# A change to a kernel

A Trainium2 kernel in raw Bass. Each change is traced through the code before it is run; then its result is given, and at the end why.

## The inputs

From the reference program:

~~~python
D_MODEL = 1024
BATCH = 1
SEQ = 1024
DEPTH = 1
D_MIX = D_MODEL
D_SGU = D_MIX // 2
SGU_GROUPS = 4
SGU_GROUP_DIM = D_SGU // SGU_GROUPS
CHUNK = 128
N_HEADS = 8
HEAD_DIM = (D_MIX - D_SGU) // N_HEADS
N_KV_HEADS = 2
GQA_GROUP = N_HEADS // N_KV_HEADS
ROT_DIM = HEAD_DIM // 4
ROPE_THETA = 500000.0
IDX_HEADS = 8
IDX_DIM = 64
TOPK_MAX = 256
Q_BLOCK = 128
D_FF = 4 * D_MODEL
EPS = 1e-6
COL_SIZES = (D_SGU, D_SGU,
             N_HEADS * HEAD_DIM,
             N_KV_HEADS * HEAD_DIM,
             N_KV_HEADS * HEAD_DIM,
             IDX_HEADS * IDX_DIM,
             IDX_DIM,
             IDX_HEADS)
D_IN = sum(COL_SIZES)
_first_inputs = first_inputs
_narrow_inputs = first_inputs
RWKV_WIDTH = D_MODEL // 2
RWKV_HEAD = 64
RWKV_HEADS = RWKV_WIDTH // RWKV_HEAD
DECAY_LORA = 64
AAA_LORA = 64
GATE_LORA = 128
LNX_EPS = 64e-5
DECAY_SCALE = math.exp(-0.5)
SSM_WIDTH = D_MODEL // 2
SSM_GROUP = 16
SSM_GROUPS = SSM_WIDTH // SSM_GROUP
SSM_STATE = 64
def setup_inputs(seed=0):
    out = dict(first_inputs(seed))
    for name, value in second_inputs(seed + 1).items():
        if name != "x":
            out[name + "_2"] = value
    return out
def setup_inputs(seed=0):
    import zlib
    import numpy as np
    out = dict(_drawn_inputs(seed))
    spreads = {}
    factors = {}
    for name, (base, spread) in spreads.items():
        noise = np.random.default_rng([zlib.crc32(name.encode()), seed]).standard_normal(out[name].shape)
        drawn = base * np.exp(spread * noise) if base else spread * noise
        out[name] = __import__('jax').numpy.asarray(drawn.astype(out[name].dtype))
    for name, factor in factors.items():
        out[name] = (out[name] * factor).astype(out[name].dtype)
    return out
~~~

## The kernel

This version passes the check below. Parts that the changes do not touch are left out, as marked.

~~~python
from contextlib import ExitStack, nullcontext
import numpy as np
import concourse.bass as bass
from concourse import mybir
P = 128
S = 1024
D = 1024
HALF = 512
KT = D // P
NT = S // P
D_SGU = 512
HEADS = 8
# ... lines 13 to 50 left out
CONSTS = [
    ("ident", 128), ("ones", 128), ("head_ones", 128), ("rope_swap", 128), ("t_ge_s", 128),
# ... lines 53 to 61 left out
        self.sem = nc.alloc_semaphore(name) if ctx is None else ctx.enter_context(nc.semaphore(name))
# ... lines 63 to 67 left out
        self.sem, self.of, self.base, self.every = of.sem, of, base, every
    def at(self, count):
        return self.of.n + self.base + self.every * count
class Core:
    def __init__(self, nc, ctx, dram):
# ... lines 73 to 75 left out
        self.psum = ctx.enter_context(nc.psum_tensor("psum", [P, 8, HALF], F32))
# ... lines 77 to 91 left out
        self.sq_ready = self.flag("square_ready")
# ... lines 93 to 100 left out
        self.pool_done = self.flag("pool_done")
# ... lines 102 to 125 left out
    def stay_busy(self, pe, bank, times):
        for _ in range(times):
            pe.matmul(self.psum[:, bank, 0:P], self.const("ident"), self.const("ident"), start=True, stop=True)
# ... lines 129 to 135 left out
    def const(self, name):
        at, n = CONST_AT[name]
        return self.consts[:, at:at + n]
# ... lines 139 to 145 left out
    def wait(self, n=None):
# ... lines 147 to 151 left out
    sem, value = chain
# ... lines 153 to 169 left out
def rms_norm(nc, K, ctx, src, tiles, out, gain, bias=None, add=None, size=None, eps="eps",
             side=None, store=None):
    size = size or tiles * P
    with ExitStack() as ctx:
        sq = K.sbuf(ctx, "squares", [P, 2, S])
# ... lines 175 to 178 left out
        sq0, used0, root0, scale0, scaled0 = (K.sq_ready.n, K.sq_used.n, K.root_ready.n,
                                              K.scale_ready.n, K.scaled.n)
        with nc.Block(no_gpsimd_drain=True) as block:
# ... lines 182 to 195 left out
            def _(act):
                for p in range(pairs):
                    if p >= 2:
                        act.wait_ge(K.sq_used.sem, used0 + p - 1)
                    act.activation(sq[:, p % 2, :], src[:, 2 * p, :], ACT.Square).then_inc(K.sq_ready.sem, 1)
# ... lines 201 to 211 left out
            def _(pe):
                for p in range(pairs):
                    pe.wait_ge(K.pair_summed.sem, pair0 + p + 1)
                    for h in range(2):
                        mm = pe.matmul(K.psum[:, 4 + h, :], K.const("ones"),
# ... lines 217 to 220 left out
            def _(dve):
                for p in range(pairs):
# ... lines 223 to 227 left out
                    dve.wait_ge(K.sq_ready.sem, sq0 + p + 1)
# ... lines 229 to 244 left out
    K.sq_ready.n += pairs
# ... lines 246 to 277 left out
def opening(nc, K, x, of, cos, sin, room, w_val):
# ... lines 279 to 281 left out
    psum = K.psum
    with ExitStack() as ctx:
# ... lines 284 to 299 left out
        sq0, sq_used0, root0, dve0, act0, pe0 = (f.n for f in (K.sq_ready, K.sq_used, K.root_ready, K.dve_done,
                                                               K.act_done, K.pe_done))
        _, after = K.turn_of_ring()
# ... lines 303 to 313 left out
        with nc.Block(no_gpsimd_drain=True) as block:
# ... lines 315 to 337 left out
            def _(pe):
# ... lines 339 to 353 left out
                for t in range(KT):
                    pe.wait_ge(K.sq_ready.sem, sq0 + t + 1)
                    for h in range(2):
                        mm = pe.matmul(psum[:, 4 + h, :], K.const("ones"), sq[:, t % 2, h * HALF:(h + 1) * HALF],
# ... lines 358 to 362 left out
                for t in range(KT):
                    mm = pe.matmul(psum[:, 6, t:t + 1], part[:, t * P:(t + 1) * P], K.const("ones")[:, 0:1],
# ... lines 365 to 369 left out
                add_to_row(K.const("ones")[:, 0:1], second, False, True)
                for t in range(KT):
                    if t % 4 == 0:
                        pe.wait_ge(row_kept.sem, row_kept.n + t // 4 + 1)
                    mm = pe.matmul(psum[:, 7, t:t + 1], row[:, t * P:(t + 1) * P], K.const("ones")[0:1, 0:1],
# ... lines 375 to 378 left out
            def _(dve):
# ... lines 380 to 397 left out
                c(dve.tensor_scalar(turns[:, P:2 * P], K.const("rope_swap"), 1.0, None, op0=ALU.mult, op1=ALU.add,
                                    accum_out=other_sign[:]))
                c(dve.tensor_tensor(out=other_sign[:], in0=other_sign[:], in1=K.col("inv_freq"), op=ALU.mult))
                dve.tensor_copy(rows_again.rearrange("p (a i) -> p a i", i=16),
                                K.const("ident")[0:16, 0:16].unsqueeze(1).broadcast_to([16, 8, 16])).then_inc(rows_ready, 1)
# ... lines 403 to 429 left out
            def _(act):
# ... lines 431 to 438 left out
                for t in range(KT):
# ... lines 440 to 442 left out
                    act.activation(sq[:, t % 2, :], x[:, t, :], ACT.Square).then_inc(K.sq_ready.sem, 1)
# ... lines 444 to 458 left out
        for f, many in tuple((f, 16) for f in landed) + ((K.load_done, 16), (K.slab_used, len(by_pe)), (K.sq_ready, KT),
# ... lines 460 to 486 left out
def rotate_and_score(nc, K, x, parts, rot, cos, sin, packed, score, val, w_idx, w_val, bits):
# ... lines 488 to 490 left out
    psum = K.psum
    used0, loaded0 = K.slab_used.n + RING, [f.n for f in K.slab_loaded]
    ahead, after = K.turn_of_ring()
# ... lines 494 to 500 left out
    with ExitStack() as ctx:
# ... lines 502 to 505 left out
        slots = [score[:, 2 * S:3 * S], score[:, 3 * S:4 * S]] + [rot[:, t, :] for t in (5, 7, 8, 9)]
        SLOTS = len(slots)
        partner = rot[:, 6, :]
# ... lines 509 to 527 left out
        def relu(i):
            return rot[:, N + i % BUFFERS, 0:(steps[i][0] + 1) * P]
        def relus_by(i):
            return 2 * last_unit[i // 2] + i % 2 + 1
        with nc.Block(no_gpsimd_drain=True) as block:
# ... lines 533 to 574 left out
            def _(pe):
                def score_unit(u):
# ... lines 577 to 582 left out
                    for j in range(2):
                        b, h = steps[2 * p + j]
                        rows = slice((h % 2) * HD, (h % 2 + 1) * HD)
                        mm = pe.matmul(dots(u, j), rot[rows, QI + h // 2, b * P:(b + 1) * P], rot[rows, KI, lo:lo + w],
# ... lines 587 to 619 left out
            def _(act):
# ... lines 621 to 639 left out
                for t in range(N):
# ... lines 641 to 648 left out
                    act.activation(rot[:, t, :], two(2 * (t % 2)), ACT.Copy).then_inc(K.acc_free.sem, 1)
# ... lines 650 to 652 left out
            def _(pool):
                def pack(t):
# ... lines 655 to 658 left out
                    for h in range(2):
                        pool.dma_start(packed[at + h * TURN:at + (h + 1) * TURN, :], rot[h * HD:h * HD + TURN, t, :]) \
                            .then_inc(rows_packed, 16)
                def unpack(g):
                    pool.wait_ge(rotated, g + 1)
                    for n, t in enumerate(GROUPS[g]):
                        for h in range(2):
                            at = 2 * TURN * n + h * TURN
                            pool.dma_start(rot[h * HD:h * HD + TURN, t, :], packed[at:at + TURN, :]).then_inc(unpacked.sem, 16)
# ... lines 668 to 775 left out
    K.slab_high.n += N
    K.slab_split.n += N
    K.acc_free.n += N
    K.tile_high.n += KT
    for f, many in ((mod_added, LATER), (unpacked, 32 * sum(len(g) for g in GROUPS)), (values_made, NT), (values_copied, NT)):
        f.n += many
    K.tile_split.n += KT
    for t in range(N):
# ... lines 784 to 790 stand in the diff
def select_and_gate(nc, K, parts, merged, score, bits, rot, rot_operand, found, cos, sin, packed, turn_operands):
    high, low = parts
    zu = merged[:, 0:4, :]
    TILES = len(SCORED)
    NARROW, FOLDS = TILES - 1, 3
    UNFOLDED = (0, 1, 2, 3, 4, 6, 8, 9, 10, 11, 15, 16, 19, 21, 22, 23, 24, 25, 26, 27, 28)
    folded = [i for i in range(31) if i not in UNFOLDED]
    LEFT = (SCORED[NARROW] + 1) * P >> (FOLDS - 1)
    ours, theirs = slice(SIGNED, TILES), slice(0, SIGNED)
    slabs = 2 * RING
    ahead, after = K.turn_of_ring()
    assert ahead
    with ExitStack() as ctx:
# ... lines 804 to 812 left out
        below = K.sbuf(ctx, "below_zero", [P, TILES])
        most, side, grow = (K.sbuf(ctx, n, [P, SIGNED]) for n in ("most_less", "side", "to_next"))
        take, sign, test, top = (ints(n, [P, TILES]) for n in ("bit_taken", "sign_bits", "test_bits", "top_bit"))
        step = ints("step_bits", [P, 31, TILES])
        w = K.sbuf(ctx, "w_spatial", [P, 4, P])
        bias = K.sbuf(ctx, "b_spatial", [P, 4, P])
        ms = K.sbuf(ctx, "mean_squares", [P, NT, 4])
        marks = K.sbuf(ctx, "marks", [P, (SCORED[NARROW] + 1) * P])[:]
# ... lines 821 to 828 stand in the diff
        mod_made = K.shared_flag("mod_added")
        (token_ready, token_gelued, gate_gelued, squared, mean_made, power_set, inverted, normed, mask_made,
         mix_ready, mix_biased, test_made, signs_counted, narrow_folded, rows_packed, rotated) = (K.flag(n).sem for n in (
             "token_ready", "token_gelued", "gate_gelued", "gate_squared", "gate_mean",
             "minus_half_set", "gate_inverted", "gate_normed", "gate_mask_made", "mix_ready", "mix_biased", "test_made",
             "signs_counted", "narrow_folded", "last_rot_rows_packed", "last_rows_rotated"))
        part_rounded, part_split, part_used, late_kept = (K.flag(n).sem for n in (
            "part_rounded", "part_split", "part_used", "late_tile_kept"))
# ... lines 837 to 853 left out
        with nc.Block(no_gpsimd_drain=True) as block:
            @block.sync
            def _(sp):
                sp.dma_start(w[:], K.dram["w_spatial"]).then_inc(K.load_done.sem, 16)
                sp.dma_start(bias[:], K.dram["b_spatial"].broadcast_to([P, 4, P])).then_inc(K.load_done.sem, 16)
                def pack(g, n):
                    t = LATE_GROUPS[g][n]
                    for h in range(2):
                        at, of = (2 * n + h) * TURN, h * HD
                        sp.dma_start(packed[at:at + TURN, :], rot[of:of + TURN, t, :]).then_inc(rows_packed, 16)
                        for u in range(2):
                            sp.dma_start(partner[at + 8 * u:at + 8 * u + 8, :], rot[of + 8 - 8 * u:of + 16 - 8 * u, t, :]) \
                                .then_inc(rows_packed, 16)
                def unpack(g):
                    sp.wait_ge(rotated, 3 * g + 3)
                    for n, t in enumerate(LATE_GROUPS[g]):
                        for h in range(2):
                            at = (2 * n + h) * TURN
                            sp.dma_start(rot[h * HD:h * HD + TURN, t, :], packed[at:at + TURN, :]).then_inc(unpacked.sem, 16)
# ... lines 873 to 901 left out
            def _(pe):
# ... lines 903 to 917 left out
                def sum_mod(n, t):
                    return pe.matmul(K.psum[:, 7, n * KT + t:n * KT + t + 1], zu[:, n, t * P:(t + 1) * P],
                                     K.const("ones")[:, 0:1], start=True, stop=True)
# ... lines 921 to 973 left out
                        tokens(n, slot)
                for n in range(len(LATE_TILES)):
                    late_tile(n)
                gate(0)
                gate(1)
                gate(2)
                mix(0)
                mix(1)
# ... lines 982 to 993 stand in the diff
                    act.wait_ge(K.slab_used.sem, used0 + RING + RING + t + 1)
                    act.wait_ge(K.pe_done.sem, pe0 + 1)
                    act.activation(zu[:, t, :], K.psum[:, 2 * t:2 * t + 2, :].rearrange("p b f -> p (b f)"),
                                   ACT.Gelu_apprx_tanh).then_inc(gate_gelued, 1)
                def square(n):
                    act.wait_ge(token_gelued, n + 1)
                    if n:
                        act.wait_ge(squared, n)
                    else:
                        act.wait_ge(K.pe_done.sem, pe0 + 1)
                    for g in range(4):
                        ins = act.activation(scrap[:, g * P:(g + 1) * P], zv[:, n, g * P:(g + 1) * P], ACT.Square,
# ... lines 1006 to 1013 left out
                def keep_late(n):
                    act.wait_ge(part_used, n + 1)
                    bank = LATE_BANKS[n]
                    act.activation(rot[:, LATE_TILES[n], :], K.psum[:, bank:bank + 2, :].rearrange("p b f -> p (b f)"), ACT.Copy) \
# ... lines 1018 to 1048 left out
                for i in range(31):
                    count_signs(i)
                    if i in KEPT:
                        keep_late(KEPT[i])
                    for n in GELUS.get(i, ()):
                        gelu(n)
                    if i in ROUNDED:
                        round_part(ROUNDED[i])
                    if i in SQUARES:
                        square(SQUARES[i])
# ... lines 1059 to 1067 stand in the diff
                    b, before = SCORED[NARROW], FOLDS * folded.index(i)
                    pool.wait_ge(test_made, i + 1)
                    pool.tensor_scalar(marks, score[:, score_at(b):score_at(b + 1)], test[:, NARROW:NARROW + 1].bitcast(F32),
                                       None, op0=ALU.is_ge).then_inc(narrow_folded, 1)
                    for n in range(1, FOLDS):
                        width = (b + 1) * P >> n
                        pool.wait_ge(narrow_folded, before + n)
                        pool.tensor_tensor(out=marks[:, 0:width], in0=marks[:, 0:width], in1=marks[:, width:2 * width],
# ... lines 1076 to 1109 left out
                def gated(m):
                    g, h = m // 2, m % 2
                    pool.wait_ge(mix_biased, m + 1)
                    pool.tensor_tensor(out=zu[:, g, h * HALF:(h + 1) * HALF], in0=mixed[m],
                                       in1=zu[:, g, h * HALF:(h + 1) * HALF], op=ALU.mult).then_inc(K.pool_done.sem, 1)
# ... lines 1115 to 1136 left out
                gated(0)
                gated(1)
                for m in (2, 3, 4, 5):
                    gated(m)
            @block.vector
            def _(dve):
                c = Chain(dve, K.dve_done)
                def add_bias(m):
                    g = m // 2
                    dve.wait_ge(mix_ready, m + 1)
                    if m in (4, 5):
                        dve.wait_ge(K.pool_done.sem, pool0 + m - 3)
                    dve.scalar_tensor_tensor(
# ... lines 1150 to 1152 left out
                        .then_inc(mix_biased, 1)
# ... lines 1154 to 1244 left out
                c(dve.scalar_tensor_tensor(out=grow[:], in0=count[:, theirs], scalar=TOPK - 0.5, in1=grow[:],
                                           op0=ALU.is_ge, op1=ALU.mult))
                c(dve.tensor_tensor(out=found[:, theirs].bitcast(F32), in0=found[:, theirs].bitcast(F32), in1=grow[:],
                                    op=ALU.add))
                for m in range(2, 8):
                    add_bias(m)
                K.dve_done.n = c.n
    K.load_done.n += 32
# ... lines 1253 to 1259 stand in the diff
        f.n += 16 * many
def attend(nc, K, rot, val, never, found, out, gated):
    LOGITS, TURNED, VALUES = 4, 2, 0
    COPIES, SUMS = 4, 4
    order = [1] + SCORED + [0]
    steps = [(b, u) for b in order for u in range(HEADS)]
    pairs = len(steps) // 2
# ... lines 1267 to 1279 left out
    with ExitStack() as ctx:
        logit = rot[:, 0:COPIES, :]
# ... lines 1282 to 1284 left out
        turned = K.sbuf(ctx, "p_turned_sbuf", [P, 2, NT, 2, 4, P])
# ... lines 1286 to 1289 left out
        scrap = K.sbuf(ctx, "square_out", [P, HEADS * HD])
        ms = K.sbuf(ctx, "mean_square", [P, 2])
        power = K.sbuf(ctx, "power", [P, 1])
        away = K.sbuf(ctx, "away", [P, 1])
        (logits_ready, logits_masked, exp_done, p_turned, copied_by_act, copied_by_dve, pv_ready, y_evicted, y_by_token,
         sum_inverted, y_made, y_squared, mean_made, inverted, y_scaled, y_turned, y_stored, power_set, gain_taken) = (K.flag(n).sem for n in (
             "logits_ready", "logits_masked", "exp_done", "p_turned", "p_copied_by_act", "p_copied_by_dve", "pv_ready",
             "y_evicted", "y_by_token", "sum_inverted", "y_made", "y_squared", "y_mean_made", "y_inverted", "y_scaled",
# ... lines 1298 to 1304 stand in the diff
            if n <= HALF:
                return psum[:, bank, 0:n]
            return psum[:, bank:bank + 2, :].rearrange("p b f -> p (b f)")[:, 0:n]
        def wait_copied(eng, n):
            eng.wait_ge(p_copied[copier(n)], copied_by[n])
        def turned_bank(n):
            i, half = banks[n]
            b, u = steps[i]
            k, width = 4 * half, min(4, b + 1 - 4 * half)
            return (turned[:, (i // HEADS) % 2, k:k + width, u % 2, u // 2, :],
# ... lines 1315 to 1336 left out
                eng.wait_ge(pv_ready, i // HEADS - 1)
        with nc.Block(no_gpsimd_drain=True) as block:
            @block.gpsimd
            def _(pool):
                for h in range(2):
                    half = gated[:, 3, h * HALF:(h + 1) * HALF]
                    pool.tensor_tensor(out=half, in0=out[:, 0, h * HALF:(h + 1) * HALF], in1=half, op=ALU.mult) \
                        .then_inc(K.pool_done.sem, 1)
# ... lines 1345 to 1352 stand in the diff
                wait_ties(pool, 1)
                for t in range(4):
                    pool.wait_ge(gain_taken, t + 1)
                    pool.tensor_tensor(out=gated[:, t, :], in0=gated[:, t, :], in1=gated_root, op=ALU.mult) \
                        .then_inc(gated_normed.sem, 1)
                pool.wait_ge(power_set, 1)
                for a in range(NT):
                    m = ms[:, a % 2:a % 2 + 1]
# ... lines 1361 to 1363 left out
            def _(pe):
                def logits(p):
# ... lines 1366 to 1368 left out
                    for lo in range(0, n, HALF):
                        w = min(HALF, n - lo)
                        for i in pair:
# ... lines 1372 to 1375 left out
                            mm = pe.matmul(psum[:, logit_banks(i)[lo // HALF], 0:w],
                                           rot[rows, Q + u // 2, b * P:(b + 1) * P], rot[rows, KK, lo:lo + w],
# ... lines 1378 to 1380 left out
                def turn(i):
                    b = steps[i][0]
                    pe.wait_ge(exp_done, i + 1)
                    for half in range(1 if b < 4 else 2):
# ... lines 1385 to 1387 left out
                        for k in range(4 * half, min(b + 1, 4 * half + 4)):
                            mm = pe.transpose(psum[:, TURNED + n % 2, (k % 4) * P:(k % 4 + 1) * P],
                                              logit[:, i % COPIES, k * P:(k + 1) * P], K.const("ident"))
                        mm.then_inc(p_turned, 1)
                def values(a, part):
# ... lines 1393 to 1399 left out
                    for k in range(part * (b + 1) // 4, (part + 1) * (b + 1) // 4):
                        for g in range(2):
                            mm = pe.matmul(psum[g * HD:(g + 1) * HD, VALUES + a % 2, :], val[:, k, g * HD:(g + 1) * HD],
                                           turned[:, a % 2, k, g].rearrange("p j t -> p (j t)"),
# ... lines 1404 to 1406 left out
                def by_token(a):
                    pe.wait_ge(y_evicted, a + 1)
                    for j in range(4):
                        mm = pe.transpose(psum[:, VALUES + a % 2, j * P:(j + 1) * P], y_t[:, a % 2, j * P:(j + 1) * P],
                                          K.const("ident"))
                    mm.then_inc(y_by_token, 1)
                def turn_y(a):
                    pe.wait_ge(y_scaled, a + 1)
                    flat = y[:, a % 2].rearrange("p h d -> p (h d)")
                    for j in range(4):
# ... lines 1417 to 1434 stand in the diff
                    if p == VALUES_FROM:
                        pe.wait_ge(gated_rooted.sem, gated_rooted.n + 1)
                    if VALUES_FROM <= p <= pairs:
                        values((p - VALUES_FROM) // 4, (p - VALUES_FROM) % 4)
                    if p == pairs + 1:
                        for part in range(4):
# ... lines 1441 to 1448 stand in the diff
                        if a == NT - 2:
                            K.stay_busy(pe, LOGITS + 1, 14)
                        turn_y(a)
                K.stay_busy(pe, LOGITS + 1, 7)
            @block.scalar
            def _(act):
                def exponentials(i):
                    b, u = steps[i]
# ... lines 1457 to 1466 left out
                def mean_square(a):
# ... lines 1468 to 1470 left out
                    act.activation(scrap[:], y[:, a % 2].rearrange("p h d -> p (h d)"), ACT.Square,
                                   accum_out=ms[:, a % 2:a % 2 + 1]).then_inc(y_squared, 1)
                def log_gated():
                    act.wait_ge(gated_summed.sem, gated_summed.n + 1)
                    act.activation(gated_root, psum[:, GATED_SUM:GATED_SUM + 2, :].rearrange("p b f -> p (b f)"), ACT.Ln,
                                   scale=1.0 / D_SGU, bias=K.col("eps")).then_inc(gated_rooted.sem, 1)
                def root_gated():
                    act.wait_ge(gated_rooted.sem, gated_rooted.n + 1)
                    act.activation(gated_root, gated_root, ACT.Exp, scale=-0.5).then_inc(gated_rooted.sem, 1)
# ... lines 1480 to 1489 stand in the diff
                    for n in copies_of(i - 1, 0):
                        to, of = turned_bank(n)
                        wait_turned(act, n)
                        act.activation(to, of, ACT.Copy).then_inc(copied_by_act, 1)
                    for a in due(i, EVICT, HEADS):
                        evict(a)
                    for a in due(i, SQUARE, HEADS):
                        mean_square(a)
            @block.vector
            def _(dve):
# ... lines 1500 to 1516 left out
                    if part == 4:
                        c(dve.scalar_tensor_tensor(out=s, in0=s, scalar=found_j, in1=same, op0=ALU.is_le, op1=ALU.mult))
                        selected.append(c.n)
                        assert c.n == before_ties + tie_steps * (j + 1)
                def mask(i):
                    b, u = steps[i]
                    a, n = i // HEADS, (b + 1) * P
                    if u == 0 and b in SCORED:
                        c.wait(selected[a - 1])
                    dve.wait_ge(logits_ready, i + 1)
                    if i >= COPIES:
                        dve.wait_ge(p_turned, last_bank[i - COPIES] + 1)
                    dve.tensor_tensor_reduce(out=logit[:, i % COPIES, 0:n], in0=keys(logit_banks(i)[0], n),
                                             in1=never[:, score_at(b):score_at(b + 1)], scale=-HD ** -0.5,
                                             scalar=3.0e38, op0=ALU.add, op1=ALU.min,
                                             accum_out=low[:, a % 2, u:u + 1]).then_inc(logits_masked, 1)
                def divide(a):
                    dve.wait_ge(exp_done, HEADS * (a + 1))
                    dve.reciprocal(total[:, a % SUMS, :], total[:, a % SUMS, :]).then_inc(sum_inverted, 1)
                    dve.wait_ge(y_by_token, a + 1)
# ... lines 1537 to 1558 left out
                for i in range(len(steps) + 10):
# ... lines 1560 to 1567 left out
                    if i // HEADS < len(SCORED):
                        select(i // HEADS, i % HEADS)
                    for a in due(i, DIVIDE, HEADS):
                        divide(a)
                    for a in due(i, MEAN, HEADS):
                        mean(a)
                    for a in due(i, SCALE, HEADS):
                        scale(a)
# ... lines 1576 to 1582 stand in the diff
    SLOTS, REC = 6, 7 * HALF
    x_kept, p1_kept_dram, hid_dram, s2_dram = kept
    ahead, after = K.turn_of_ring()
    assert ahead
    halves = (slice(0, HALF), slice(HALF, S))
    (x, x_operand), (room, room_operand), (hid_b, hid_operand) = x_twin, room_twin, hid_twin
    psum = K.psum
    ones = K.const("ones")
# ... lines 1591 to 1634 left out
    with ExitStack() as ctx:
# ... lines 1636 to 1769 left out
        def sum_last_squares(pe, many):
            for t in many:
# ... lines 1772 to 1774 left out
                pe.matmul(psum[:, 4, :], ones, sq_at(begin[X3_0] + t), start=t == 0, stop=t == KT - 1).then_inc(sq_summed.sem, 1)
# ... lines 1776 to 1778 left out
        with nc.Block(no_gpsimd_drain=True) if shared_block is None else nullcontext(shared_block) as block:
# ... lines 1780 to 1943 left out
            def _(pe):
                def sum_of(bank, of, begins=True, ends=True):
                    return pe.matmul(psum[:, bank, :], ones, of, start=begins, stop=ends)
# ... lines 1947 to 2127 left out
            def _(act):
                relus = [0]
                def square(j, of):
                    if taken_first(j) is not None:
                        wait_taken(act, taken_first(j))
                    act.activation(sq_at(j), of, ACT.Square).then_inc(sq_made.sem, 1)
# ... lines 2134 to 2159 left out
                def square_output(i):
# ... lines 2161 to 2170 left out
                    act.activation(tiles(stage, i % 2), of, ACT.Square).then_inc(mix_squared.sem, 1)
                def square_first_x(t):
                    act.wait_ge(added.sem, added0 + t + 1)
                    act.activation(tiles(o, t), residual(0, t), ACT.Square).then_inc(sq_made.sem, 1)
# ... lines 2175 to 2204 left out
                def square_h11(m):
                    at = tiles(stage, 2 + m % 3)
                    wait(act, h11_relu, m + 1)
                    act.activation(at, at, ACT.Square).then_inc(h11_made.sem, 1)
# ... lines 2209 to 2248 left out
                def square_hidden(at, count, signal):
                    wait(act, relu_done, count)
                    act.activation(at, at, ACT.Square).then_inc(signal.sem, 1)
# ... lines 2252 to 2921 left out
def shift_and_features(nc, K, h, parts, parts_dram, decay_dram, gate_dram, mag, s5_dram, w_ahead, block):
# ... lines 2923 to 2926 left out
    psum = K.psum
# ... lines 2928 to 2932 left out
    ahead, after = K.turn_of_ring()
# ... lines 2934 to 2955 left out
    with ExitStack() as ctx:
# ... lines 2957 to 3034 left out
        with nullcontext():
            @block.vector
            def _(dve):
# ... lines 3038 to 3066 left out
                    done(("before", j, g), dve.tensor_tensor(out=tmp[:, g, :], in0=run[:, g, :], in1=rate[:, g, :],
                                                             op=ALU.subtract))
# ... lines 3069 to 3196 left out
                def skip_diagonal():
                    for side in range(2):
                        rows = lag_rows(side, 0)
                        c(dve.tensor_tensor(
                            out=skip_at[rows].rearrange("p (t f) c -> p t f c", f=4),
                            in0=K.const("ident")[rows, rows].unsqueeze(1).unsqueeze(1).broadcast_to([16, 4, 4, 16]),
# ... lines 3203 to 3389 left out
            def _(pe):
# ... lines 3391 to 3437 left out
                def sums_by_quadrant(of):
                    for g in range(2):
                        for odd in range(2):
                            rows = of_heads(odd)
                            mm = pe.matmul(sums_of(g, odd), K.const("head_ones")[rows, rows], of[rows, g, :], start=True, stop=True)
# ... lines 3443 to 3451 left out
                def turn_win(o):
# ... lines 3453 to 3455 left out
                    for s in range(M):
                        mm = pe.transpose(psum[:, 4 + s // 4, (s % 4) * P:(s % 4 + 1) * P],
                                          win[:, o, s].rearrange("p m c -> p (m c)"), K.const("ident"))
# ... lines 3459 to 3499 left out
            def _(act):
# ... lines 3501 to 3532 left out
                def square(j, g):
# ... lines 3534 to 3537 left out
                    done(("square", j, g), act.activation(norm[:, g, :], kk[:, g, :], ACT.Square))
                def exps(j, g):
                    act.wait_ge(dve_sem, dve_at["before", j, g])
# ... lines 3541 to 3619 left out
def rwkv_chunks(nc, K, parts_dram, con, decay, y, bonus, gate, room, more_room, u_tokens, u_dram, block, w_parts):
    H, LEVELS = HEADS, 4
    TURNS = 4
    with ExitStack() as ctx:
# ... lines 3624 to 3627 left out
        (loaded_even, loaded_odd, consts_made, abde_ready, abde_masked, low_ready, low_masked, eye_made, t_started,
         off_made, turned, turned_copied, bv_ready, bv_copied) = signals(
# ... lines 3630 to 3667 left out
        psum = K.psum
# ... lines 3669 to 3696 left out
        with nullcontext():
            @block.sync
            def _(sp):
# ... lines 3700 to 3703 left out
                for n in range(1, NT):
                    if n >= 2:
                        sp.wait_ge(turned, TURNS * (n - 1))
# ... lines 3707 to 3720 left out
            def _(pe):
# ... lines 3722 to 3768 left out
                def turn_alpha(n):
# ... lines 3770 to 3773 left out
                    all_quadrants(lambda k, odd, j: psum[ROWS[odd], 4, (k * WT + j) * CH:(k * WT + j + 1) * CH],
                                  lambda k, odd, j: x[ROWS[odd], ALPHA, j, chunk(1 - k)],
                                  lambda k, odd, j: eye[ROWS[odd], :]).then_inc(turned, 1)
                def turn_v(n):
# ... lines 3778 to 3784 left out
                    mm.then_inc(turned, 1)
                def turn_ends(n):
                    pe.wait_ge(low_masked, n + 1)
                    for c in range(2):
                        for j in range(WT):
                            mm = pe.transpose(psum[:, 6 + c, j * P:(j + 1) * P], pair(n, slice(0, P), BETA_END, j, c),
                                              K.const("ident"))
                        mm.then_inc(turned, 1)
# ... lines 3793 to 3809 left out
                def turn_t(n, lv):
# ... lines 3811 to 3814 left out
                    for j in range(WT):
                        mm = pe.transpose(psum[:, 2, j * P:(j + 1) * P], flat(T[:, n % 2, 2 * j:2 * j + 2, :]),
                                          K.const("ident"))
# ... lines 3818 to 3909 left out
                def variance(n):
                    pe.wait_ge(squared, n + 1)
                    pe.wait_ge(upper_x_made, min(n + 2, NT))
                    pe.matmul(psum[:, 3, :], K.const("head_ones"), sq[:], start=True, stop=True).then_inc(var_ready, 1)
# ... lines 3914 to 3985 left out
            def _(act):
                def copy_alpha(n):
                    act.wait_ge(turned, TURNS * n + 1)
# ... lines 3989 to 3992 left out
                def copy_v(n):
                    act.wait_ge(turned, TURNS * n + 2)
# ... lines 3995 to 3997 left out
                def copy_ends(n):
                    for c in range(2):
                        act.wait_ge(turned, TURNS * n + 3 + c)
# ... lines 4001 to 4030 left out
                def square(n):
# ... lines 4032 to 4034 left out
                    act.activation(sq[:].rearrange("p (j t) -> p j t", j=WT), y[:, :, tokens(n)], ACT.Square) \
# ... lines 4036 to 4085 left out
            def _(dve):
                wait_u2(dve)
                dve.memset(z[:, 0], 0.0).then_inc(z_made, 1)
                dve.scalar_tensor_tensor(out=centre[:], in0=K.const("head_ones"), scalar=-1.0 / HD,
                                         in1=K.const("ident"), op0=ALU.mult, op1=ALU.add).then_inc(centre_made, 1)
# ... lines 4091 to 4235 left out
            def _(pool):
                ident = K.const("ident")
# ... lines 4238 to 4286 left out
    ahead, after = K.turn_of_ring()
# ... lines 4288 to 4365 left out
def ssm_steps(nc, K, s5, u, places):
    mag, table, q, win_t, toeplitz = s5
    u_t, t, run, x = places
    psum = K.psum
# ... lines 4370 to 4382 left out
    def turn_u(pe, four):
# ... lines 4384 to 4387 left out
        else:
            pe.wait_ge(K.dve_done.sem, at["turned", four - 2])
        for g in range(2):
            for i in range(4):
                mm = pe.transpose(psum[:, turn_banks[four] + g, i * P:(i + 1) * P], u[:, 2 * (4 * four + i) + g, :],
                                  K.const("ident"))
# ... lines 4394 to 4412 left out
    def turn_inputs(c, four):
# ... lines 4414 to 4424 left out
        at["turned", four] = c.n
        for o, op in ((0, ALU.add), (1, ALU.subtract)):
            c.wait(at["turned", four] - 2 + 2 * o)
            c.step(dve.tensor_tensor(out=t[:, o], in0=t[:, o], in1=run[:, o], op=op))
    def scan(c, four):
        dve = c.eng
        for o in range(2):
            c.wait(at["turned", four] + 1 + o)
# ... lines 4433 to 4454 left out
def rwkv_output(nc, K, out, y, parts, w_parts, g_a, gate_dram, s5, s5_dram, u_dram, last_tile, ssm, block):
# ... lines 4456 to 4459 left out
    psum = K.psum
    used0, loaded0 = K.slab_used.n + RING, [f.n for f in K.slab_loaded]
    high0, split0, tile0, xhigh0 = K.slab_high.n, K.slab_split.n, K.tile_split.n, K.tile_high.n
    free0, gated0, load0, pool0 = K.acc_free.n + 2, K.posted.n + 2, K.load_done.n, K.pool_done.n
    ahead, after = K.turn_of_ring()
# ... lines 4465 to 4469 left out
    with nullcontext():
# ... lines 4471 to 4491 left out
        with nullcontext():
            @block.sync
            def _(sp):
# ... lines 4495 to 4512 left out
                sp.wait_ge(K.pool_done.sem, pool0 + 1)
# ... lines 4514 to 4524 left out
            def _(pool):
                last_tile["shift_bonus"](NT - 1)
                pool.wait_ge(K.tile_split.sem, tile0 + 2 * WT)
                pool.memset(toeplitz, 0.0).then_inc(K.pool_done.sem, 1)
# ... lines 4529 to 4628 left out
    for f, many in ((K.slab_used, N), (K.slab_high, N), (K.slab_split, N), (K.tile_high, BY_ACT + WT), (K.tile_split, 2 * WT), (late_rounded, WT - BY_ACT),
                    (K.acc_free, N), (K.posted, N), (K.load_done, 16 * LOADS), (K.pool_done, 1), (landed[0], 16),
# ... lines 4631 to 4634 left out
def ssm_blocks(nc, K, s5, ssm, y, block):
    mag, table, q, win_t, toeplitz = s5
    N, B, QUADS = SSM_TILES, BLOCK, SSM_TILES // 4
    psum = K.psum
    with ExitStack() as ctx:
# ... lines 4640 to 4647 left out
        with nullcontext():
# ... lines 4649 to 4658 left out
            def _(pe):
# ... lines 4660 to 4682 left out
                def turn_y(four):
                    pe.wait_ge(out_copied, 2 * four + 2)
                    for half in range(2):
                        if four:
                            pe.wait_ge(y_made, 2 * (four - 1) + half + 1)
                        for i in range(4):
                            of = y_tok[:, four % 2, 4 * half + i].rearrange("p s g c -> p (s g c)")
                            mm = pe.transpose(psum[:, 6 + half, i * P:(i + 1) * P], of, K.const("ident"))
# ... lines 4691 to 4734 left out
def combine(nc, K, ya, yb, ys, gate, gate_operand, gate_dram, last_four, block):
# ... lines 4736 to 4742 left out
    psum = K.psum
    weights = [K.dram["w_glu"][n // 2 + KT * (n % 2)] for n in range(N)]
    ahead, after = K.turn_of_ring()
# ... lines 4746 to 4750 left out
    with ExitStack() as ctx:
# ... lines 4752 to 4755 left out
        gated, mixed, half_ready, half_passed = (K.flag(n).sem for n in (
# ... lines 4757 to 4763 left out
        with nullcontext():
# ... lines 4765 to 4854 left out
            def _(dve):
# ... lines 4856 to 4861 left out
                def gate_value(t):
                    dve.wait_ge(landed[t // 2].sem, landed0[t // 2] + 16)
                    dve.wait_ge(K.acc_free.sem, accfree0 + 2 * t + 1)
                    dve.tensor_tensor(out=yb[:, t, :], in0=yb[:, t, :], in1=gate[:, t, :], op=ALU.mult).then_inc(gated, 1)
                def mix(t, cols, count):
                    dve.wait_ge(gated, t + 1)
# ... lines 4868 to 4898 left out
def build(nc, dram):
    with ExitStack() as ctx:
        K = Core(nc, ctx, dram)
        full, narrow = KT * P, WT * P
        K.ring_order = [
            (dram["w_ada"], full), ([dram["w_rot"][t] for t in ROT_ORDER], full), (dram["w_v"], full),
            (dram["w_out"], full), ([dram["w_shift"][t] for t in SHIFT_ORDER], full), (dram["w_u2"], full),
            (dram["w_rwkv_proj"], narrow), ([dram["w_glu"][n // 2 + KT * (n % 2)] for n in range(2 * KT)], narrow),
            (dram["w_out2"], full),
        ]
        K.passing = []
        x_t = dram["x"].rearrange("(t p) s -> p t s", p=P)
        merged, merged_operand = K.twin(ctx, "merged", [P, KT, S])
        with ExitStack() as proj:
            rot, rot_operand = K.twin(proj, "q_k_qi_ki", [P, 10, S])
# ... lines 4914 to 4918 left out
            with ExitStack() as angles:
                turns = [K.twin(angles, name, [P, S]) for name in ("cos", "sin", "rot_rows")]
                cos, sin, packed = (turn for turn, _ in turns)
                with ExitStack() as inner:
                    parts = K.pair(inner, "h", [P, KT, S])
                    w_val = score[:, 0:KT * 136].rearrange("p (k f) -> p k f", k=KT)
                    opening(nc, K, merged, x_t, cos, sin, rot, w_val)
                    rotate_and_score(nc, K, merged, parts, rot, cos, sin, packed, score, val, w_idx, w_val, bits)
                select_and_gate(nc, K, parts, merged, score, bits, rot, rot_operand, found, cos, sin, packed,
                                [operand for _, operand in turns])
            attend(nc, K, rot, val, score, found, merged[:, 4:8, :], merged[:, 0:4, :])
# ... lines 4930 to 4956 left out
        with ExitStack() as sm:
            y = K.sbuf(sm, "y", [P, WT, S])
            with ExitStack() as rw:
# ... lines 4960 to 4972 left out
                turned, run = (K.sbuf(rw, name, [P, 2, 4, P]) for name in ("turned_inputs", "scanned"))
                states = K.ring[:, :, WT * P:2 * WT * P].rearrange("p (b o) (s f) -> p b o s f", b=2, s=4)
                u_place, u_rows = [u_early], y[:].rearrange("p t (n f) -> p (t n) f", f=P)
                ssm = ssm_steps(nc, K, s5, u_rows, (u_place, turned, run, states))
# ... lines 4977 to 5005 left out
def shape_constants():
# ... lines 5007 to 5012 left out
    put("ones", np.ones((P, P)))
# ... lines 5014 to 5108 left out
~~~

## The check

Each version is built for the chip and then run in the instruction-level simulator with its race detector on. The run must end, and the outputs must be finite and agree with the reference within bounds. A version can fail by a data race, a semaphore race, a deadlock, NaN or inf, wrong values, a read of memory that it has not written, or a refusal by the build. The simulator fills memory that was never written with NaN and refuses most reads of bytes that still belong to an earlier tile.

## Change 1, to the kernel above

~~~diff
--- before.py
+++ after.py
@@ -784,7 +784,7 @@
         K.slab_loaded[t % RING].n += 16
     for q in range(FIRST_BY_RING, LATER):
         K.slab_loaded[RING_MODS[(q - FIRST_BY_RING) % 2]].n += 16
-GATED_SQUARES, GATED_SUM = (4, 0, 1), 0
+GATED_SUM = 0
 LATE_BANKS = (0, 2, 4)
 PARTS = ("v 0", "v 1", "v 2", "v 3", "tile 7", "tile 8", "tile 9", "u 0", "u 1", "u 2", "u 3")
 PART_ROOMS = (0, 1, 2, 3, 0, 1, 0, 1, 0, 1, 4)
@@ -821,8 +821,6 @@
         partner, partner_operand = K.twin(ctx, "rot_partners", [P, S])
         mixed = [rot[:, 2 + m // 2, m % 2 * HALF:(m % 2 + 1) * HALF] for m in range(4)] * 2
         mixed[6:8] = [merged[:, 4, m * HALF:(m + 1) * HALF] for m in range(2)]
-        gated_squares = [rot[:, o, :] for o in GATED_SQUARES]
-        gated_squared = K.sq_ready
         scrap = zu[:, 3, 0:HALF]
         used0, loaded0, load0 = K.slab_used.n, [f.n for f in K.slab_loaded], K.load_done.n
         pool0, pe0 = K.pool_done.n, K.pe_done.n
@@ -982,12 +980,6 @@
                 gate(3)
                 mix(2)
                 mix(3)
-                pe.wait_ge(mix_biased, 4)
-                for t, squares in enumerate(gated_squares):
-                    pe.wait_ge(gated_squared.sem, gated_squared.n + t + 1)
-                    for h in range(2):
-                        pe.matmul(K.psum[:, GATED_SUM + h, :], K.const("ones"), squares[:, h * HALF:(h + 1) * HALF],
-                                  start=(t == 0), stop=False)
             @block.scalar
             def _(act):
                 def gelu_gate(t):
@@ -1059,9 +1051,6 @@
                     if i in GATES:
                         gelu_gate(GATES[i])
                 gelu_gate(3)
-                for t, squares in enumerate(gated_squares):
-                    act.wait_ge(K.pool_done.sem, pool0 + 2 * t + 2)
-                    act.activation(squares, zu[:, t, :], ACT.Square).then_inc(gated_squared.sem, 1)
             @block.gpsimd
             def _(pool):
                 def fold_narrow(i):
@@ -1253,7 +1242,6 @@
     unpacked.n += 32 * sum(len(tiles) for tiles in LATE_GROUPS)
     K.pool_done.n += 6
     K.pe_done.n += 1
-    K.sq_ready.n += len(GATED_SQUARES)
     mod_made.n += 1
     K.slab_used.n += slabs
     for f, many in zip(K.slab_loaded, slab_loads):
@@ -1298,7 +1286,7 @@
              "y_turned", "y_stored", "power_set", "gated_gain_taken"))
         psum = K.psum
         p_copied = (copied_by_act, copied_by_dve)
-        gated_squares = turned[:, 1].rearrange("p k g j t -> p (k g j t)")[:, 0:S]
+        gated_squares = turned[:, 1].rearrange("p k g j t -> p (k g j t)")[:, 0:4 * S].rearrange("p (t s) -> p t s", t=4)
         gated_root = rot[:, COPIES, :]
         gated_squared, gated_summed, gated_rooted, gated_normed = K.sq_ready, K.sq_used, K.root_ready, K.scaled
         def keys(bank, n):
@@ -1345,8 +1333,7 @@
                 pool.memset(power[:], -0.5).then_inc(power_set, 1)
                 wait_ties(pool, 0)
                 for t in range(4):
-                    if t == 3:
-                        pool.wait_ge(gated_squared.sem, gated_squared.n + 1)
+                    pool.wait_ge(gated_squared.sem, gated_squared.n + t + 1)
                     pool.tensor_scalar(gated[:, t, :], gated[:, t, :], K.col("g_out_sgu", t), None, op0=ALU.mult) \
                         .then_inc(gain_taken, 1)
                 pool.wait_ge(gated_rooted.sem, gated_rooted.n + 2)
@@ -1417,18 +1404,19 @@
                         mm = pe.transpose(psum[:, VALUES + a % 2, j * P:(j + 1) * P], flat[:, j * P:(j + 1) * P],
                                           K.const("ident"))
                     mm.then_inc(y_turned, 1)
-                def sum_gated():
-                    pe.wait_ge(gated_squared.sem, gated_squared.n + 1)
+                def sum_gated(t):
+                    pe.wait_ge(gated_squared.sem, gated_squared.n + t + 1)
                     for h in range(2):
-                        mm = pe.matmul(psum[:, GATED_SUM + h, :], K.const("ones"), gated_squares[:, h * HALF:(h + 1) * HALF],
-                                       start=False, stop=True)
-                    mm.then_inc(gated_summed.sem, 1)
+                        mm = pe.matmul(psum[:, GATED_SUM + h, :], K.const("ones"), gated_squares[:, t, h * HALF:(h + 1) * HALF],
+                                       start=(t == 0), stop=(t == 3))
+                    if t == 3:
+                        mm.then_inc(gated_summed.sem, 1)
                 for name in ("rot_unpacked", "rot_last_unpacked"):
                     pe.wait_ge(K.shared_flag(name).sem, K.shared_flag(name).n)
                 for p in range(pairs + 5):
                     if p < pairs:
                         logits(p)
-                    if p < 4:
+                    if p < 2:
                         K.stay_busy(pe, LOGITS + 1, 3)
                     if 1 <= p <= pairs:
                         turn(2 * p - 2)
@@ -1441,8 +1429,8 @@
                             values(NT - 1, part)
                     if 1 <= p <= pairs:
                         turn(2 * p - 1)
-                    if p == 2:
-                        sum_gated()
+                    if 1 <= p <= 4:
+                        sum_gated(p - 1)
                     for a in due(p, BY_TOKEN, 4):
                         by_token(a)
                     for a in due(p, TURN_Y, 4):
@@ -1480,10 +1468,11 @@
                 for i in range(len(steps) + 8):
                     if i < len(steps):
                         exponentials(i)
-                    if i == 3:
-                        act.wait_ge(K.pool_done.sem, K.pool_done.n + 2)
-                        act.activation(gated_squares, gated[:, 3, :], ACT.Square).then_inc(gated_squared.sem, 1)
-                    if i == 5:
+                    if i < 4:
+                        if i == 3:
+                            act.wait_ge(K.pool_done.sem, K.pool_done.n + 2)
+                        act.activation(gated_squares[:, i, :], gated[:, i, :], ACT.Square).then_inc(gated_squared.sem, 1)
+                    if i == 7:
                         log_gated()
                     if i == 9:
                         root_gated()
@@ -1576,7 +1565,7 @@
                     for a in due(i, STORE, HEADS):
                         store(a)
                 K.dve_done.n = c.n
-        for f, n in ((gated_squared, 1), (gated_summed, 1), (gated_rooted, 2), (gated_normed, 4), (K.pool_done, 2)):
+        for f, n in ((gated_squared, 4), (gated_summed, 1), (gated_rooted, 2), (gated_normed, 4), (K.pool_done, 2)):
             f.n += n
 def mix_and_ffn(nc, K, x_twin, room_twin, hid_twin, weights, x_from, w_up, w_down, gain, bias, first, x_dram, kept, out=None, shared_block=None, begun=None):
     OUTS, MIX, PAIRS, STEPS = 4, 2 * KT, FT // 2, 56
~~~

### Trace

1. The diff, hunk by hunk.
   - Constants: `GATED_SQUARES` is dropped; `GATED_SUM = 0` stays.
   - `select_and_gate` setup: `gated_squares` (rot slots 4, 0, 1) and the alias `gated_squared` go.
   - Its PE: the wait on `mix_biased` 4 and six matmuls into PSUM banks 0 and 1 go.
   - Its ACT: three waits on `pool_done` (+2, +4, +6) and three squares go.
   - Its totals: `K.sq_ready.n += 3` goes.
   - `attend`: `gated_squares` grows from S to 4*S elements of `turned[:, 1]`, viewed as [P, 4, S].
   - Pool: waits on the square for every t instead of only t = 3.
   - PE: `sum_gated(t)` runs at p = 1..4 with start at t = 0 and stop at t = 3; `stay_busy` runs for p < 2 instead of p < 4.
   - ACT: squares at i = 0..3, `log_gated` at 7 instead of 5.
   - Totals: `gated_squared` counts 4.

2. Shape and bounds. `turned` is [P, 2, 8, 2, 4, 128], so `turned[:, 1]` flattens to 8*2*4*128 = 8192 elements. 4*S is 4096, which fits and covers k = 0..3 of slot 1. The view `[:, t, h*512:(h+1)*512]` is a 512-column moving operand, one fp32 bank per matmul. ACT writes SBUF, PE reads SBUF. No allocation grows.

3. Semaphore totals. Before: 3 increments of `sq_ready` in the first function plus 1 in the second. Now it is 0 and 4, and the host counters change alike (`+= 3` removed, 1 becomes 4). Waits use `gated_squared.n + t + 1` with t = 0..3, and ACT is the only incrementer. `gated_summed` still gets one increment, on the t = 3 matmul; `gated_rooted` still gets two. These agree.

4. Does slot 1 of `turned` get overwritten too early? `turned_bank` uses `(i // HEADS) % 2`, so slot 1 is first written for step 8. Its transpose is `turn(2*5 - 2)` at p = 5. `sum_gated(3)` is at p = 4, earlier on PE. The copy of step 8 waits through `wait_turned` (its ACT call is printed) on a later transpose. The Trainium skill states that matmuls start and complete in program order on TensorE, and a transpose is a matmul, so all reads of the squares are over before that signal. Closed.

5. Are banks 0 and 1 free from p = 1 until the logarithm? Transposes of probabilities use banks 2 and 3 (`TURNED + n % 2`), and the logits and `stay_busy` start at bank 4. `VALUES + a % 2` uses banks 0 and 1, but waits at `VALUES_FROM` for `gated_rooted` + 1. `VALUES_FROM` itself is not printed. With 64 steps there are 32 pairs; a = 0..6 in four parts is 28 calls ending at p = 32, and a = 7 is done at p = 33, so it is 5. The wait thus stands after `sum_gated(3)` on PE, and `log_gated` raises the flag on completing its read of both banks.

6. Accumulation. t = 0 has `start=True` on each bank, t = 1, 2 accumulate, and t = 3 has `stop=True`. Other groups interleaved are in other banks, and the skill limits the clearing of written bits to one bank. The old group opened in one function and closed in the other; the new one is whole, and sums 4 tiles as before. Values are the same.

7. Deadlock, first trips. ACT i = 0: exponentials, square 0, count 1. i = 1: count 2. PE p = 1: `logits(1)`, `turn(0)`, `turn(1)` needing `exp_done` 2, then `sum_gated(0)` needing count 1. p = 2 needs count 2, p = 3 count 3, p = 4 count 4. The count 4 square at i = 3 waits for `pool_done.n + 2`, from the first two Pool multiplies, which precede the Pool's waits. It closes.

8. Deadlock at `log_gated`, i = 7. ACT runs `exponentials(7)` first, giving `exp_done` 8, then waits for `sum_gated(3)`. That stands behind `turn(6)` and `turn(7)` on PE. For b = 1 there is one bank per step, so `turn(7)` needs the bank of step 5, copied at ACT i = 6 if ACT is the copier; `turn(6)` needs step 4, at i = 5. Neither needs a copy that stands after the logarithm at i = 7. `logits(4)`, before them, depends on masks of earlier steps; its waits are left out, but it stands before the turns at p = 4 as before. `root_gated` at i = 9 waits on the logarithm, its own predecessor. No cycle.

9. Pool overwrite of `gated`. `tensor_scalar` in place on `gated[:, t, :]` now waits count t + 1, which completes after ACT read that tile. All four WAR hazards close. The later multiply by the root still waits `gated_rooted` + 2.

10. Did the removed waits protect something? The old ACT waits made the Pool's `gated(0)`..`gated(5)` complete within the first block. Now ACT reads `gated[:, 0..2, :]` at i = 0..2 with no `pool_done` wait; that wait stands only at i = 3. Also, `gated(4)` reads `mixed[4]`, that is `rot[:, 2, 0:512]`, which the DVE's `mask(2)` writes. Does the block boundary order them? In `attend` the Pool reads `out[:, 0]`, that is `merged[:, 4]`, written by DVE `add_bias(6)` and `(7)`, with no printed wait ahead of it. So the block end synchronises engines at least for DVE results. The flag `no_gpsimd_drain=True` leaves open whether the Pool's last multiply is waited for to completion; the exit code is not printed.

11. How late is that multiply? `gated(5)` waits only for `mix_biased` 6; the DVE then still does `add_bias(6)` and `add_bias(7)` before the block ends. In `attend` ACT first runs `exponentials(0)` after logits and a mask, and reads `gated[:, 2]` only at i = 2. In time the access is far off; formally it rests on the block's end.

12. Removal elsewhere. Rot slots 0, 1 and 4 lose a use, nothing printed reads it afterwards, and slot 4 (`gated_root`) is written whole by the logarithm before use. The `mix_biased` 4 wait guarded banks 0 and 1 against DVE reads; in `attend` PE's first write there is behind the block end, which orders DVE. `stay_busy` for fewer p only removes writes to bank 5.

13. Weighing. Counts, banks, slots and the new waits all close. The riskiest new access is ACT's square of `gated[:, 2, :]` at i = 2 without a Pool wait; it is closed by the block boundary if that covers the Pool's completion, which the printed lines suggest but do not prove. The forecast is a pass, with a data race as the main alternative.

Verdict before the run: it passes the check (chance of passing: 69 in 100).

### Result

The version failed with a data race.

~~~text
RaceCondition: Single-core race (core 0)
READ(merged) without proper synchronization with prior op WRITE(merged) which is Pool instruction #168, but this READ is only synchronized with Pool instructions through #167.
Prior Instruction I-2726 :  PL TensorTensor wait:S[mix_biased]>=3 out=[dt.float32@merged_set+1024:[[8192, 128], [1, 512]]] in=[dt.float32@q_k_qi_ki_set+3072:[[10240, 128], [1, 512]], dt.float32@merged_set+1024:[[8192, 128], [1, 512]]] op=AluOpType.mult  update:S[pool_done]++1
Current Instruction I-4414 : ACT Activation out=[dt.float32@p_turned_sbuf_set+9216:[[16384, 128], [1, 1024]]] in=[dt.float32@merged_set+1024:[[8192, 128], [1, 1024]], 0, 1, 0] func=ActivationFunctionType.Square  update:S[square_ready]++1
~~~

## Trying a fix

Step 10 found it: I-2726 is `gated(2)` (`mix_biased` 3), and I-4414 is the square of `gated[:, 1, :]` at i = 1. Restoring ACT's deleted `pool0 + 6` wait before the block end covers those tiles and also `mask(2)` against `gated(4)` and `gated(5)`.

~~~diff
--- before.py
+++ after.py
@@ -1052,4 +1052,5 @@
                         gelu_gate(GATES[i])
                 gelu_gate(3)
+                act.wait_ge(K.pool_done.sem, pool0 + 6)
             @block.gpsimd
             def _(pool):
~~~

ACT leaves the block only after all six Pool multiplies, and the block end passes that order to DVE and PE, as in the passing version. No count or space changes. `gated(5)` needs nothing from ACT after `gelu_gate(3)`, so no cycle arises. The remaining risk is a fault hidden in the larger `gated_squares`, whose four tiles are written early in memory used by earlier tiles, or in left-out waits around the later logarithm. A pass is likely. Chance of passing: 86 in 100.

The patched version passed the check.

The pass confirms that one wait orders ACT's reads after the Pool's writes; the patched version was not run on a chip. It cures the fault and keeps the squares in `attend`, but gives up any overlap of `attend` with the last Pool multiplies. No run showed the `mask(2)` hazard alone. The text before the patch names one multiply too many: `n = (b + 1) * P` is 256, so `mask(2)` meets the half that `gated(4)` reads, not the one of `gated(5)`. That no cycle arises rested partly on left-out lines of the Pool and the DVE; the run, which ended, bears it out.

## Why change 1 failed

A read needs an order that reaches the last write of what it reads, and the end of a block opened with `no_gpsimd_drain=True` does not give that for the Pool's last work. Before the change, ACT's `pool0 + 2 * t + 2` waits, up to six, gave it, and the block end carried it to the other engines.

What remained after the change is likely indirect: `add_bias(5)` waits for `pool0 + m - 3`, that is 2, so whatever follows the DVE also follows `gated(0)` and `gated(1)`. Those two finish tile 0, so square 1 is the first to fail.

A chip lacks the order too: the Trainium skill's architecture page says engines synchronise only through semaphores. Stale tiles are possible there, depending on timing; not run.

The trace in hindsight. Step 10 reached the place and let it go. It noted that "ACT reads `gated[:, 0..2, :]` at i = 0..2 with no `pool_done` wait". It then argued from a DVE result, `merged[:, 4]` read by Pool, that the block boundary orders engines "at least for DVE results", and left the Pool's last multiply open. That says nothing about Pool results, and `no_gpsimd_drain=True` on the block points the other way.

Printed code pointed to the reach of the remaining order: `if m in (4, 5)` makes the DVE wait for pool counts 1 and 2 only, while `K.pool_done.n += 6` counts six.

Step 11 then used elapsed time, which orders nothing, and looked at tile 2 at i = 2 although tile 1 at i = 1 comes first. Step 13 repeats that choice when it calls the square of `gated[:, 2, :]` the riskiest access.

Step 10 also named `mask(2)` against `gated(4)` and left it to the same boundary; step 13 does not weigh it at all. In the patched version ACT's wait for `pool0 + 6` stands before the block end, so that overwrite is ordered as well. Step 10 missed a like pair: `mask(3)` overwrites the start of rot slot 3, which `gated(2)` reads as `mixed[2]`, and the printed DVE waits reach only pool count 2. The same wait for `pool0 + 6` orders it.

Step 13 weighed the boundary as a likely cover, against the flag.

To carry over. When a change removes a wait on Pool work in a block opened with `no_gpsimd_drain=True`, count how many Pool increments the remaining waits still cover. Check that count against every later read of Pool's outputs and every overwrite of its inputs or outputs.
